# A change to a kernel

A Trainium2 kernel in Tile. Each change is traced through the code before it is run; then its result is given, and at the end why.

## The inputs

From the reference program:

~~~python
D_MODEL = 1024
BATCH = 1
SEQ = 512
DEPTH = 2
MEM_LEN = 256
D_FF = 2816
CONV_CH = 256
CONV_W = 31
SC_CH = 256
SC_W = 3
N_HEADS = 8
HEAD_DIM = 64
ATT_W = N_HEADS * HEAD_DIM
IDX_HEADS = 4
IDX_DIM = 64
TOPK_MAX = 256
Q_BLOCK = 128
ROPE_THETA = 10000.0
XA_HEADS = 4
XA_DIM = D_MODEL // XA_HEADS
MIX_W = CONV_CH + SC_CH + ATT_W
SPLIT_SIZES = (CONV_CH, CONV_CH,
               SC_CH, SC_CH, SC_CH,
               ATT_W, ATT_W, ATT_W,
               IDX_HEADS * IDX_DIM, IDX_DIM, IDX_HEADS)
N_IN = sum(SPLIT_SIZES)
SPLIT_POINTS = tuple(int(v) for v in np.cumsum(SPLIT_SIZES)[:-1])
IDX_SCALE = (IDX_HEADS ** -0.5) * (IDX_DIM ** -0.5)
EPS = 1e-6
MLA_HEADS = 4
MLA_NOPE = 128
MLA_ROPE = 64
MLA_V = 128
MLA_Q_RANK = 384
MLA_KV_RANK = 256
MLA_ROPE_BASE = 10000.0
GLA_HEADS = 4
GLA_DK = 32
GLA_DV = 64
GLA_GATE_RANK = 16
GLA_GATE_NORM = 16.0
GLA_CHUNK = 64
RET_HEADS = 4
RET_DK = 32
RET_DV = 64
RET_CHUNK = 64
RET_ROPE_BASE = 10000.0
D_IN = sum(IN_SIZES)
def setup_inputs(seed=0):
    out = dict(first_inputs(seed))
    for name, value in second_inputs(seed + 1).items():
        if name != "x":
            out[name + "_2"] = value
    return out
def setup_inputs(seed=0):
    import zlib
    import numpy as np
    out = dict(_drawn_inputs(seed))
    spreads = {}
    factors = {'ffn1_norm': 3.982,
     'conf_ln_g': 4.667,
     'conf_ln_b': 3.669,
     'xa_norm': 8.0,
     'mem_norm': 8.0,
     'ffn2_norm': 3.561,
     'final_norm': 3.674,
     'mla_q_norm_2': 6.896,
     'mla_out_norm_2': 9.217,
     'gla_b_gate_2': 8.0,
     'gla_out_norm_2': 21.883,
     'ret_out_norm_2': 33.301,
     'ffn_norm_2': 3.228,
     'ffn_conv_b_2': 4.66,
     'final_norm_2': 21.581}
    for name, (base, spread) in spreads.items():
        noise = np.random.default_rng([zlib.crc32(name.encode()), seed]).standard_normal(out[name].shape)
        drawn = base * np.exp(spread * noise) if base else spread * noise
        out[name] = __import__('jax').numpy.asarray(drawn.astype(out[name].dtype))
    for name, factor in factors.items():
        out[name] = (out[name] * factor).astype(out[name].dtype)
    return out
~~~

## The kernel

This version passes the check below. Parts that the changes do not touch are left out, as marked.

~~~python
from contextlib import ExitStack
from fractions import Fraction
import numpy as np
import concourse.bass as bass
from concourse import mybir
F32 = mybir.dt.float32
F32R = mybir.dt.float32r
I32 = mybir.dt.int32
AF = mybir.ActivationFunctionType
ALU = mybir.AluOpType
P = 128
D, F, S, M = 1024, 2816, 512, 256
# ... lines 13 to 19 left out
LAG = 8.0
# ... lines 21 to 27 left out
def _feat(w, kt=None):
# ... lines 29 to 36 left out
def prep(inp):
# ... lines 38 to 57 left out
    for l in range(DEPTH):
        w = a["w_in"][l]
        head = np.concatenate([w[:, first], np.zeros((D, P - 68), w.dtype)], 1)
        w1.append(_feat(np.concatenate([head, w[:, order]], 1)))
        wv1.append(_tok(w[:, v], 512, 2))
# ... lines 63 to 70 left out
    cq, ckv, kr, gq, gk, gv, gl, gg, rq, rk, rv, rg = [np.arange(off[i], off[i + 1]) for i in range(12)]
    order = np.concatenate([gq, gk, rq, rk, cq, ckv, gg, rg])
# ... lines 73 to 77 left out
    for l in range(DEPTH):
        w = a["w_in_2"][l]
        head = np.concatenate([w[:, first], np.zeros((D, P - 80), w.dtype)], 1)
        w2.append(_feat(np.concatenate([head, w[:, order]], 1)))
        wv2.append(_tok(w[:, np.concatenate([gv, rv])], 512, 2))
        uq.append(_feat(a["mla_w_uq_2"][l][:, np.concatenate([nope, rope])]))
        ukv.append(_feat(a["mla_w_ukv_2"][l][:, kn]))
        uv.append(_tok(a["mla_w_ukv_2"][l][:, kn + 128], 512, 2))
    o["w_in2"], o["w_v2"] = np.stack(w2), np.stack(wv2)
    o["uq"], o["ukv"], o["uv"] = np.stack(uq), np.stack(ukv), np.stack(uv)
    o["w_out2"] = np.stack([_feat(a["w_out_2"][l]) for l in range(DEPTH)])
    o["gla_w"] = np.ascontiguousarray(a["gla_w_gate_2"])
    c = []
    for l in range(DEPTH):
        for n in ("ffn1_norm", "mix_norm", "xa_norm", "mem_norm", "ffn2_norm"):
            c.append(_cols(a[n][l]))
        for t in range(2):
            c.append(a["conf_dw"][l][:, t * P:(t + 1) * P].T)
        c += [_cols(a["conf_dw_b"][l]), _cols(a["conf_ln_g"][l]), _cols(a["conf_ln_b"][l])]
        for t in range(2):
            c.append(a["sc_dw"][l][:, t * P:(t + 1) * P].T)
    c.append(_cols(a["final_norm"]))
    for l in range(DEPTH):
        for n in ("attn_norm", "mla_q_norm", "mla_kv_norm", "mla_out_norm", "gla_b_gate", "gla_out_norm",
                  "ret_out_norm", "ffn_norm"):
            c.append(_cols(a[n + "_2"][l]))
        for t in range(FT):
            c.append(a["ffn_conv_w_2"][l][:, t * P:(t + 1) * P].T)
        c.append(_cols(a["ffn_conv_b_2"][l]))
    c.append(_cols(a["final_norm_2"]))
# ... lines 108 to 111 left out
def consts():
# ... lines 113 to 127 left out
    cm, sm = np.cos(ang), np.sin(ang) * sgn[:, None]
# ... lines 129 to 136 left out
    kd = np.exp(lg[h4][None, :] * (127.0 - r)[:, None])
    cd = np.exp(lg[h4] * 128.0)[:, None]
    bd = (h4[:, None] == (np.arange(256) // 64)[None, :]).astype(f)
    sc = 32.0 ** -0.5
    o["tab"] = np.stack([cm, sm, cr, sr]).astype(f)
    o["c2"] = np.concatenate([dt * sc, qd, kd * sc, cd, bd, half], 1).astype(f)
    lv = []
    for l in range(7):
        s = 1 << l
        i = np.arange(64)
        lv.append((r[:, None] // (2 * s) == (i // s)[None, :]) & (r[:, None] % (2 * s) < s))
    o["lv"] = np.concatenate(lv, 1).astype(np.int32)
    return o
def drain(*gens):
    for g in gens:
        for _ in g:
            pass
# ... lines 154 to 159 left out
def chain(*gens):
    for g in gens:
        yield from g
class Build:
    def __init__(self, tc, ctx, A, dbg):
        self.tc, self.nc, self.A, self.dbg = tc, tc.nc, A, dbg
        nc = tc.nc
        self.cp = ctx.enter_context(tc.tile_pool(name="cp", bufs=1))
        self.wp = ctx.enter_context(tc.tile_pool(name="wp", bufs=2))
        self.xp = ctx.enter_context(tc.tile_pool(name="xp", bufs=KT))
        self.sp = ctx.enter_context(tc.tile_pool(name="sp", bufs=2))
        self.pa = ctx.enter_context(tc.tile_pool(name="pa", bufs=4, space=bass.MemoryType.PSUM))
        self.pb = ctx.enter_context(tc.tile_pool(name="pb", bufs=3, space=bass.MemoryType.PSUM))
# ... lines 173 to 184 left out
        self.one = self.cp.tile([P, P], F32, name="one")
        nc.gpsimd.memset(self.one, 1.0)
# ... lines 187 to 192 left out
    def weave(self, lead, total, *sides, lag=LAG):
        self.done, spent = 0.0, [0.0] * len(sides)
        self.log, self.pin, self.lag = [], None, lag
        for c in lead:
            self.done += c
            self.aside = True
            for i, (g, need) in enumerate(sides):
                while g is not None and spent[i] < need * self.done / total:
                    n = next(g, None)
                    if n is None:
                        break
                    spent[i] += n
            self.aside = False
        self.log = []
    def mm(self, *a, **k):
        i = self.nc.tensor.matmul(*a, **k).ins
        if self.aside:
            self.log.append((self.done, i.name))
        elif self.log:
            while self.log and self.log[0][0] <= self.done - self.lag:
# ... lines 213 to 216 left out
    def constants2(self, pool):
        nc, A = self.nc, self.A
# ... lines 219 to 223 left out
        at = 0
        for n, w in (("dt", 512), ("qd", 128), ("kd", 128), ("cd", 1), ("bd", 256), ("half", 2)):
            setattr(self, n, k2[:, at:at + w])
            at += w
# ... lines 228 to 234 left out
    def wload(self, src, kt, cols=P):
        nc = self.nc
        n = kt * cols
        raw = self.wp.tile([P, 1024], F32, name="raw", bufs=2)
        hi = self.wp.tile([P, 1024], F32R, name="hi")
# ... lines 240 to 255 left out
    def proj(self, out, src, xs):
        kt = len(xs)
        k = 0
        while k < kt:
            c = min(8, kt - k)
            if kt - k > 8:
                c = -(-(kt - k) // -(-(kt - k) // 8))
            hi, lo = self.wload(src[:, k:k + c], c)
            for j in range(c):
                xh, xl = xs[k + j]
                self.mm3(out, hi[:, j], lo[:, j], xh, xl, k + j == 0, k + j == kt - 1)
                yield 0.65 * out.shape[-1] / S
            k += c
    def proj_tok(self, outs, src, xs, cols):
        mm = self.mm
        g, _, ks, _ = src.shape
# ... lines 272 to 283 left out
        return self.xp.tile([P, S], F32R, name="xh"), self.xp.tile([P, S], F32R, name="xl")
    def split(self, t, g=None, to=None):
        nc = self.nc
        h, l = to or self.operand()
        if g is None:
            nc.scalar.activation(h, t, AF.Copy)
            self.last = nc.vector.tensor_tensor(l, t, h.bitcast(F32), op=ALU.subtract)
        else:
            nc.scalar.activation(h, t, AF.Copy, scale=g)
            self.last = nc.vector.scalar_tensor_tensor(l, t, g, h.bitcast(F32), op0=ALU.mult, op1=ALU.subtract)
        return h, l
    def squares(self, tiles, n=S, scale=None):
        nc = self.nc
        acc = self.sp.tile([P, S], F32, name="acc")[:, :n]
        for k, t in enumerate(tiles):
            c = 1.0 if scale is None else scale[:, k:k + 1]
            if k == 0:
                nc.scalar.activation(acc, t, AF.Square, scale=c)
            else:
                sq = self.sp.tile([P, S], F32, name="sq")[:, :n]
                nc.scalar.activation(sq, t, AF.Square, scale=c)
                nc.gpsimd.tensor_tensor(acc, acc, sq, op=ALU.add)
        return acc
    def turn(self, out, hi, lo):
        self.mm(out, hi, self.identr, start=True, stop=False)
        self.mm(out, lo, self.identr, start=False, stop=True)
    def parts(self, r):
        h, l = [self.sp.tile([P, 32], F32R, name="part", bufs=4)[:, :r.shape[-1]] for _ in range(2)]
# ... lines 312 to 314 left out
    def means(self, accs, by=None):
        by = self.one[:, 0:1] if by is None else by
# ... lines 317 to 325 left out
        return self.sp.tile([P, 32], F32, name="tiny", bufs=8)[:, :n]
    def rsqrt(self, v, out):
# ... lines 328 to 330 left out
        for _ in range(3):
# ... lines 332 to 334 left out
    def rstd(self, accs, d, eps, pool=None, name="tiny", by=None):
        pm = self.means(accs, by)
        n = pm.shape[-1]
        v, r = self.tiny(n), self.tiny(n, pool, name)
        self.nc.vector.tensor_scalar(v, pm, 1.0 / d, eps, op0=ALU.mult, op1=ALU.add)
        self.rsqrt(v, r)
        return r
# ... lines 342 to 348 left out
    def wide(self, r, pool=None, name="rstd"):
        n = r.shape[-1] * P
        o = (pool or self.sp).tile([P, n], F32, name=name)
        self.nc.scalar.activation(o, self.spread(r), AF.Copy)
        return o
# ... lines 354 to 362 left out
    def attend(self, sm, jobs, cost, depth=2):
        nc = self.nc
        def first(j):
# ... lines 366 to 368 left out
            p = sm.tile([P, S], F32, name="p", bufs=depth)[:, :w]
            mx = sm.tile([P, 1], F32, name="mx", bufs=depth + 4)
            sums = sm.tile([P, 1], F32, name="sums", bufs=depth + 4)
# ... lines 372 to 374 left out
            ph = sm.tile([P, S], F32R, name="ph", bufs=depth + 1)[:, :w]
            return self.split(p, sums, to=(ph, sm.tile([P, S], F32R, name="pl", bufs=depth + 1)[:, :w]))
        def turned(i, j, p):
# ... lines 378 to 382 left out
            pT = sm.tile([P, S], F32, name="pT", bufs=2)[:, :w]
# ... lines 384 to 388 left out
        def values(j, pT):
            nkb = j["w"] // P
            for m, o in enumerate(j["outs"]()):
                for kb in range(nkb):
                    self.mm(o, j["v"](kb, m), pT[:, kb * P:(kb + 1) * P], start=kb == 0, stop=kb == nkb - 1)
            late = j["done"]()
            if late is not None:
                more.append(late)
        one, two, more = [], [], []
        def step():
            more[:] = [g for g in more if next(g, None) is not None]
            if len(two) > 0:
                values(*two.pop(0))
            if len(one) > depth or (one and i is None):
                k, j, p = one.pop(0)
                two.append((j, turned(k, j, p)))
        for i, j in enumerate(jobs):
            one.append((i, j, first(j)))
# ... lines 407 to 409 left out
        while one or two or more:
# ... lines 411 to 416 left out
    def ffn(self, xs, rs, gu, dn, conv=None, half=True, mid=None):
        nc = self.nc
        with ExitStack() as c:
# ... lines 420 to 422 left out
            for m in range(FT):
                pg, pu = self.ps(), self.ps()
                drain(self.proj(pg, gu[m, 0], xs))
                if m == 0:
                    rs = rs()
                drain(self.proj(pu, gu[m, 1], xs))
# ... lines 429 to 442 left out
                nc.scalar.activation(t1, t1, AF.Silu)
# ... lines 444 to 447 left out
                hs.append(self.split(t2, to=(h, l)))
                if mid is not None and m == 3:
                    with self.tc.issue_after(self.last.ins):
                        mid()
            for m in range(KT):
                py = self.ps()
                drain(self.proj(py, dn[m], hs))
# ... lines 455 to 458 left out
    def norm(self, g, eps=1e-6, tok=None):
        xs = [self.split(self.x[k], g[:, k:k + 1]) for k in range(KT)]
        if tok is None:
            return xs, lambda: self.wide(self.rstd([self.squares(self.x)], D, eps))
        r = self.rstd([self.squares(self.x)], D, eps, tok, "rtok")
        return xs, self.wide(r), r
    def finish(self, g, out, eps=1e-6):
        nc = self.nc
        x = self.x
        acc = self.squares(x[:-1])
# ... lines 469 to 471 left out
        for i in range(ST):
            for t in (acc, sq):
                self.mm(pm[:, i:i + 1], t[:, i * P:(i + 1) * P], self.one[:, 0:1], start=t is acc, stop=t is sq)
# ... lines 475 to 478 left out
        with self.tc.tile_pool(name="fin", bufs=1) as fp:
# ... lines 480 to 490 left out
    def two_norms(self, gf, ga, pool, eps=1e-6):
# ... lines 492 to 495 left out
        xs = [self.split(x[k], gg[:, k:k + 1]) for k in range(KT)]
        a1, a2 = [self.sp.tile([P, S], F32, name="acc") for _ in range(2)]
# ... lines 498 to 510 left out
        def late():
            r = self.wide(r1)
# ... lines 513 to 515 left out
        return xs, self.wide(rtok), rtok, late()
    def proj_group(self, src, xs, fn, g):
        kt = len(xs)
        for n in range(0, src.shape[0], g):
            hi, lo = self.wload(src[n:n + g], g * kt)
            for i in range(g):
                out = self.ps()
                for j, (xh, xl) in enumerate(xs):
                    self.mm3(out, hi[:, i * kt + j], lo[:, i * kt + j], xh, xl, j == 0, j == kt - 1)
                    yield 0.65
                fn(n + i, out)
    def add_proj(self, src, ys, k0):
        def add(m, py):
            self.nc.vector.tensor_tensor(self.x[m], py, self.x[m], op=ALU.add)
        return self.proj_group(src[:, :, k0:k0 + len(ys)], ys, add, 2)
    def trig(self):
        nc, A = self.nc, self.A
        pi = self.sp.tile([P, S], I32, name="sq")
        nc.gpsimd.dma_start(pi, A["pos"].to_broadcast([P, S]))
        r, k = [self.sp.tile([P, S], F32, name="acc") for _ in range(2)]
# ... lines 536 to 543 left out
        for i in range(6):
            u = Fraction(2) ** (-5 - 8 * i)
            q = (rest // u) * u
            parts.append(float(q))
# ... lines 548 to 575 left out
    def mem_stats(self, rp):
        nc, A = self.nc, self.A
# ... lines 578 to 587 left out
        self.mrt = self.rstd([acc], D, 1e-6, self.cp, "mrt")
        self.mrs = self.wide(self.mrt, self.cp, "mrs")
    def mixer1(self, l, g, conf, sc, gmem, rp, kvp):
        nc, A = self.nc, self.A
        dw, dwb, lng, lnb = conf
        with ExitStack() as c:
            mp = c.enter_context(self.tc.tile_pool(name="mix", bufs=1))
# ... lines 595 to 598 left out
            s4 = lambda: mp.tile([P, S], F32, name="s4", bufs=5)
            xs, rs, rtok = self.norm(g, tok=mp)
            W = A["w_in1"][l]
            cosr = mp.tile([P, S], F32, name="cosr")
            sinr = mp.tile([P, S], F32, name="sinr")
# ... lines 604 to 607 left out
            drain(self.proj(p0, W[0], xs))
            nc.vector.tensor_tensor(wr[64:96], p0[64:96], rs[64:96], op=ALU.mult)
            self.rope(tmp, p0, cosr, sinr, [ki[0:64], ki[64:128]], rows=64)
            wtok = mp.tile([P, 16], F32, name="wtok")
# ... lines 612 to 617 left out
            for t in range(2):
                pq = self.ps()
                drain(self.proj(pq, W[1 + t], xs))
                o = s4()
                self.rope(tmp, pq, cosr, sinr, [o])
                qi.append(o)
            sco = [None]
            for b in range(1, 4):
                w = (b + 1) * P
                sb = mp.tile([P, w], F32, name=f"sco{b}")
# ... lines 628 to 642 left out
                sco.append(sb)
            def topk(*blocks):
                for b in blocks:
                    m8 = mp.tile([P, 8], F32, name=f"m8{b}")
                    for _ in range(TOPK // 8):
# ... lines 648 to 652 left out
            for t in range(2):
                pv, pg = self.ps(), self.ps()
                drain(self.proj(pv, W[3 + t], xs))
                drain(self.proj(pg, W[5 + t], xs))
                sg = tmp()
                h = mp.tile([P, S + 30], F32, name=f"ha{t}")
# ... lines 659 to 663 left out
                ha.append(h)
            ya, yb, kk, qq = [], [], [], []
            vt = [mp.tile([P, S], F32, name=f"v{t}") for t in range(4)]
            def conv():
                acc = []
                for t in range(2):
                    ya.append(s4())
                    acc.append(s4())
# ... lines 672 to 693 left out
            def heads():
                for lst, o0, nm in ((kk, 7, "k"), (qq, 11, "q")):
                    for t in range(4):
                        pp = self.ps()
                        yield from self.proj(pp, W[o0 + t], xs)
                        o = mp.tile([P, S], F32, name=f"{nm}{t}")
                        self.rope(tmp, pp, cosr, sinr, [o])
                        lst.append(o)
                pv = [self.ps() for _ in range(4)]
                yield from self.proj_tok(pv, A["w_v1"][l, 0], xs, 512)
                for t in range(4):
                    nc.scalar.activation(vt[t], pv[t], AF.Copy, scale=rtok[:, t:t + 1])
            def short():
                for t in range(2):
                    pc, ph = self.ps(), self.ps()
                    yield from self.proj(pc, W[15 + t], xs)
                    yield from self.proj(ph, W[17 + t], xs)
# ... lines 711 to 720 left out
                    yield from self.proj(pb, W[19 + t], xs)
                    bt = mp.tile([P, S], F32, name=f"bt{t}")
                    nc.vector.tensor_tensor(bt, pb, rs, op=ALU.mult)
                    nc.vector.tensor_tensor(bt, bt, cv, op=ALU.mult)
                    yb.append(bt)
            cv = conv()
            top, top3 = topk(1, 2), topk(3)
            self.weave(chain(heads(), short()), 93, (top, 24), (cv, 63), (top3, 2))
            drain(top, cv)
            c1.close()
            sm = c.enter_context(self.tc.tile_pool(name="mixs", bufs=2))
            yc = [self.operand() for _ in range(4)]
            jobs = []
            po = {}
            def job(qb, h):
# ... lines 736 to 744 left out
                def done():
                    if h % 2:
                        o = po[qb, hp]
                        self.split(o, to=(yc[hp][0][:, cs], yc[hp][1][:, cs]))
                return dict(w=w, scores=scores, scale=0.125, mask=sco[qb] if qb else self.caus[:, 384:],
                            v=lambda kb, m: vt[kb][:, h * 64:(h + 1) * 64], outs=outs, done=done)
            kT = kvp.tile([P, KT, M], F32, name="kT")
            vm = kvp.tile([P, MT, D], F32, name="vm")
            att = lambda qbs: self.attend(sm, [job(qb, h) for qb in qbs for h in range(8)], lambda j: j["w"] / P)
            def swish():
                pm = self.ps(S, "b")
                for t in range(2):
                    self.mm(pm, self.one, ya[t], start=t == 0, stop=t == 1)
                for t in range(2):
                    nc.vector.scalar_tensor_tensor(ya[t], pm, -1.0 / 256, ya[t], op0=ALU.mult, op1=ALU.add)
                sq = self.squares(ya)
                yield 3.0
                r = self.parts(self.rstd([sq], 256, 1e-5))
                yield 3.0
                r = self.spread(r)
                for t in range(2):
                    nc.vector.tensor_tensor(ya[t], ya[t], r, op=ALU.mult)
                    nc.scalar.activation(ya[t], ya[t], AF.Silu, bias=lnb[:, t:t + 1], scale=lng[:, t:t + 1])
                yab.extend(self.split(y) for y in ya + yb)
                yield 3.0
            yab = []
            att1, ln = att((0, 1, 2)), swish()
            self.weave(self.mem_kv(l, gmem, rp, mp, kT, vm), 42, (att1, 44), (ln, 20), (top3, 20))
            drain(ln, top3)
            att2 = chain(att1, att((3,)))
            self.weave(self.add_proj(A["w_out1"][l], yab, 0), 21, (att2, 36))
            drain(att2)
            for _ in self.add_proj(A["w_out1"][l], yc, 4):
                pass
        return kT, vm
    def mem_kv(self, l, g, rp, mp, kT, vm):
        nc, A = self.nc, self.A
        ms = []
        for k in range(KT):
            t = rp.tile([P, M], F32, name="mraw", bufs=1)
            nc.sync.dma_start(t, A["memT"][k * P:(k + 1) * P])
            h = mp.tile([P, M], F32R, name="mh", bufs=KT)
            lo = mp.tile([P, M], F32R, name="ml", bufs=KT)
            ms.append(self.split(t, g[:, k:k + 1], to=(h, lo)))
        for n in range(KT):
            pk = self.ps(M)
            yield from self.proj(pk, A["xa_k"][l, n], ms)
            nc.vector.tensor_tensor(kT[:, n], pk, self.mrs, op=ALU.mult)
        for n in range(2):
            pv = [self.ps() for _ in range(MT)]
            yield from self.proj_tok(pv, A["xa_v"][l, n], ms, 512)
            for t in range(MT):
                nc.scalar.activation(vm[:, t, n * 512:(n + 1) * 512], pv[t], AF.Copy, scale=self.mrt[:, t:t + 1])
    def cross(self, l, g, kT, vm):
        nc, A = self.nc, self.A
        with ExitStack() as c:
            qp = c.enter_context(self.tc.tile_pool(name="xq", bufs=1))
            tp = c.enter_context(self.tc.tile_pool(name="xt", bufs=6))
            sm = c.enter_context(self.tc.tile_pool(name="xs", bufs=2))
# ... lines 804 to 807 left out
            def queries(n0, n1):
                for n in range(n0, n1):
                    pq = self.ps()
                    yield from self.proj(pq, A["xa_q"][l, n], xs)
                    t = qp.tile([P, S], F32, name=f"xq{n}")
                    nc.vector.tensor_tensor(t, pq, rs, op=ALU.mult)
                    q.append(t)
            ys = [None] * 8
            yp = c.enter_context(self.tc.tile_pool(name="xy", bufs=1))
            def job(h, qb):
                cs = slice(qb * P, (qb + 1) * P)
                if qb == 0:
                    for m in range(2):
                        ys[2 * h + m] = (yp.tile([P, S], F32R, name=f"yh{2 * h + m}"),
                                         yp.tile([P, S], F32R, name=f"yl{2 * h + m}"))
# ... lines 823 to 826 left out
                def outs():
                    t = self.ps(256) if qb % 2 else self.po.tile([P, 512], F32, name="po")
                    po.extend([t[:, :P], t[:, P:2 * P]])
                    return po
                def done():
                    for m in range(2):
                        y = ys[2 * h + m]
                        self.split(po[m], to=(y[0][:, cs], y[1][:, cs]))
                return dict(w=M, scores=scores, scale=0.0625, mask=self.caus[:, :M],
                            v=lambda kb, m: vm[:, kb, h * 256 + m * P:h * 256 + (m + 1) * P], outs=outs, done=done)
            drain(queries(0, 2))
            att = self.attend(sm, [job(h, qb) for h in range(4) for qb in range(4)], lambda j: 1.0)
            self.weave(queries(2, 8), 31.2, (att, 11))
            self.weave(self.add_proj(A["xa_o"][l], ys[:4], 0), 21, (att, 4))
            drain(att)
            drain(self.add_proj(A["xa_o"][l], ys[4:], 4))
    def linear(self, sm, mp, at, qe, kd, vt, v0, dec, res, nm):
# ... lines 844 to 853 stand in the diff
                self.mm(pu[:, 256 * (c - c0):256 * (c - c0 + 1)], kt[:, c], vt[c][:, v0:v0 + 256],
                        start=True, stop=True)
            nc.vector.tensor_tensor(u[:, c0:c0 + n], pu.rearrange("p (c v) -> p c v", v=256),
                                    self.bd[:, None].to_broadcast([P, n, 256]), op=ALU.mult)
# ... lines 858 to 864 stand in the diff
            po = self.ps(2 * P, "b").rearrange("p (i t) -> p i t", t=P)
            for i in range(2):
                if c:
                    self.mm(po[:, i], u[:, c - 1, i * P:(i + 1) * P], qe[:, cs], start=True, stop=False,
                            skip_group_check=True)
                for s in range(2):
                    h = 2 * i + s
                    self.mm(po[64 * s:64 * s + 64, i], vt[c][:, v0 + 64 * h:v0 + 64 * h + 64], a[:, h],
                            start=c == 0, stop=True, skip_group_check=True)
# ... lines 874 to 880 stand in the diff
            for i in range(2):
                t = self.sp.tile([P, S], F32, name="acc" if i else "sq")
                nc.scalar.activation(t, o[:, i], AF.Square)
                sq.append(t)
            yield 1.0
        rs = self.parts(self.rstd(sq, 64, 1e-6, by=self.half))
        yield 4.0
        for k, (o, g, gate, out, at) in enumerate(ins):
            for i in range(2):
                rp = self.ps(S, "b")
                rb = [self.sp.tile([P, S], F32, name="sq").bitcast(F32R) for _ in range(2)]
                for t, u in zip(rb, rs):
                    c0 = 16 * k + 8 * i
                    nc.vector.tensor_copy(t.rearrange("p (c e) -> p c e", e=64),
                                          u[:, c0:c0 + 8][:, :, None].to_broadcast([P, 8, 64]))
                yield 1.5
# ... lines 897 to 905 stand in the diff
        gqn, gkvn, gmo, gb, ggo, gro = par
        ys = [None] * 8
        ch = lambda t: t.rearrange("p (c t) -> p c t", t=P)
        with ExitStack() as cx:
            op = cx.enter_context(self.tc.tile_pool(name="m2", bufs=1))
            W = A["w_in2"][l]
            lat = lambda: op.tile([P, S], F32, name="lat", bufs=10)
            kr = op.tile([P, S], F32, name="kr")
# ... lines 914 to 919 stand in the diff
                yield from self.proj(p, W[n], xs)
                fn(p, out)
                return out
            with ExitStack() as ci:
                mp = ci.enter_context(self.tc.tile_pool(name="m2i", bufs=1))
                tp = ci.enter_context(self.tc.tile_pool(name="m2t", bufs=6))
                sm = ci.enter_context(self.tc.tile_pool(name="m2s", bufs=2))
                tmp = lambda: tp.tile([P, S + 2], F32, name="t")[:, :S]
                new = lambda nm, *w: mp.tile([P, *(w or (S,))], F32, name=nm)
                def tables(i, by):
                    cos, sin = tmp(), tmp()
                    nc.sync.dma_start(cos, A["tab"][i])
                    nc.sync.dma_start(sin, A["tab"][i + 1])
# ... lines 933 to 940 stand in the diff
                drain(self.proj(p0, W[0], xs))
                nc.vector.tensor_tensor(gl[64:96], p0[64:96], rs[64:96], op=ALU.mult)
                self.rope(tmp, p0, cos, sin, [kr[0:64], kr[64:128]], rows=64)
                gq = get(one(1, early[:, 0], lambda p, o: nc.vector.scalar_tensor_tensor(
                    o, p, 32.0 ** -0.5, rs, op0=ALU.mult, op1=ALU.mult)))
                wg = new("wg", P)
                nc.sync.dma_start(wg[64:80], A["gla_w"][l])
                pz = self.ps(S, "b")
                self.mm(pz, wg[64:80], gl[64:80], start=True, stop=True)
                z, e = tmp(), tmp()
                nc.vector.tensor_scalar(z, pz, gb, None, op0=ALU.add)
                nc.vector.scalar_tensor_tensor(e, z, -1.0, z, op0=ALU.mult, op1=ALU.min)
                nc.scalar.activation(e, e, AF.Exp)
                nc.scalar.activation(e, e, AF.Ln, bias=self.one[:, 0:1])
                nc.vector.scalar_tensor_tensor(z, z, 0.0, e, op0=ALU.min, op1=ALU.subtract)
                b = new("b")
                for c in range(4):
# ... lines 958 to 968 stand in the diff
                    for t in range(2):
                        ckv.append((yield from one(8 + t, lat(), mul)))
                def heads():
# ... lines 972 to 996 stand in the diff
                            trig.extend(tables(0, rq1))
                        o = lat()
                        if t < 4:
                            nc.vector.tensor_tensor(o, p, rq1, op=ALU.mult)
                            qn.append(o)
                        else:
                            self.rope(tmp, p, *trig, [o])
                            qr.append(o)
                    def key(t, p):
                        o = lat()
                        nc.vector.tensor_tensor(o, p, rkv, op=ALU.mult)
                        kn.append(o)
                    yield from self.proj_group(A["uq"][l], qs, query, 2)
                    rkv = self.wide(rkt)
                    yield from self.proj_group(A["ukv"][l], kvs, key, 4)
                    pv = [self.ps() for _ in range(4)]
                    yield from self.proj_tok(pv, A["uv"][l, 0], kvs, 512)
                    for t in range(4):
                        nc.scalar.activation(mv[t], pv[t], AF.Copy, scale=rkt[:, t:t + 1])
                def retention():
                    nc.gpsimd.tensor_tensor(ch(rqd), ch(rq), self.qd[:, None].to_broadcast([P, 4, P]), op=ALU.mult)
                    def at(c):
                        cs = slice(c * P, (c + 1) * P)
                        a = tmp()
                        for h in range(4):
                            hs = slice(32 * h, 32 * h + 32)
                            pt = self.ps(P, "b")
                            self.mm(pt, rk[hs, cs], rq[hs, cs], start=True, stop=True)
                            nc.vector.tensor_tensor(a[:, h * P:(h + 1) * P], pt, self.dt[:, h * P:(h + 1) * P],
                                                    op=ALU.mult)
                            yield 0.4
                        return ch(a)
                    def kd(t):
                        pt = self.ps(3 * P, "b").rearrange("p (c t) -> p c t", t=P)
# ... lines 1031 to 1037 stand in the diff
                def gated():
                    qk = tmp()
                    nc.gpsimd.tensor_tensor(qk, gq, gk, op=ALU.mult)
                    def ready(lv):
                        s = 1 << lv
                        nb = S // (2 * s)
                        two = lambda t: t.rearrange("p (n t) -> p n t", t=2 * s)
                        d = tmp()
                        lo_, hi_ = two(b)[:, :, :s], two(b)[:, :, s:]
                        cm = two(b)[:, :, s - 1:s].to_broadcast([P, nb, s])
                        nc.vector.tensor_tensor(two(d)[:, :, :s], cm, lo_, op=ALU.subtract)
                        nc.vector.tensor_tensor(two(d)[:, :, s:], hi_, cm, op=ALU.subtract)
                        nc.scalar.activation(d, d, AF.Exp, scale=0.0625)
                        lk, lq = tmp(), lq4[lv % 2]
                        for h in range(4):
                            hs = slice(32 * h, 32 * h + 32)
                            r4 = lambda t: t[hs].rearrange("p (c n t) -> p c n t", c=4, t=2 * s)[:, :, :, s:]
                            nc.gpsimd.tensor_tensor(lq[hs, :, h].rearrange("p c (n t) -> p c n t", t=s), r4(gq),
# ... lines 1056 to 1064 left out
                    ad = sm.tile([P, 16], F32, name="ad")
# ... lines 1066 to 1071 left out
                    for lv in range(7):
                        s = 1 << lv
                        if lv < 6:
                            lks.append(ready(lv + 1))
                        mk = self.lv[:, None, 64 * lv:64 * lv + 64].to_broadcast([P, 4, 64])
                        for c in range(4):
                            cs = slice(c * P, (c + 1) * P)
                            pt = self.ps(256, "b")
                            self.mm(pt, lks[lv][:, cs], lq4[lv % 2][:, c].rearrange("p h t -> p (h t)"),
# ... lines 1081 to 1083 left out
                                mk.rearrange("p h (n t) -> p h n t", t=s),
                                pt.rearrange("p (h n t) -> p h n t", h=4, t=s))
                            yield 1.0
                    ex, dl = tmp(), tmp()
                    nc.scalar.activation(ex, b, AF.Exp, scale=0.0625)
                    nc.vector.tensor_copy(ends, ch(ex)[:, :, P - 1])
                    nc.gpsimd.tensor_tensor(gqd, gq, ex, op=ALU.mult)
                    nc.vector.tensor_tensor(ch(dl), ch(b)[:, :, P - 1:].to_broadcast([P, 4, P]), ch(b),
                                            op=ALU.subtract)
                    nc.scalar.activation(dl, dl, AF.Exp, scale=0.0625)
                    nc.gpsimd.tensor_tensor(kdl, gk, dl, op=ALU.mult)
                def gated_out():
                    def at(c):
                        return al[:, :, c]
                        yield
                    def kd(t):
                        pt = self.ps(3 * P, "b").rearrange("p (c t) -> p c t", t=P)
# ... lines 1101 to 1118 stand in the diff
                sq = self.squares([o])
                yield 1
                r = self.parts(self.rstd([sq], 128, 1e-6))
                yield 1
                r = self.spread(r)
                nc.vector.tensor_tensor(o, o, r, op=ALU.mult)
                ys[h] = self.split(o, gmo[:, h:h + 1])
            def job(h, qb):
                r0 = 64 * (h % 2)
                w = (qb + 1) * P
                cs = slice(qb * P, w)
                po = []
                def scores(ps):
                    self.mm(ps, qn[h][:, cs], kn[h][:, :w], start=True, stop=False, skip_group_check=True)
                    self.mm(ps, qr[h // 2][r0:r0 + 64, cs], kr[r0:r0 + 64, :w], start=False, stop=True,
                                     skip_group_check=True)
                def outs():
                    po.append(self.ps(P))
                    return po
                def done():
                    if qb == 0:
                        os[h] = sm.tile([P, S], F32, name="o")
                    o = os[h]
                    nc.scalar.activation(o[:, cs], po[0], AF.Copy)
                    if qb == 3:
                        return norm(h, o)
# ... lines 1145 to 1151 stand in the diff
    nc = tc.nc
    with ExitStack() as ctx:
        B = Build(tc, ctx, A, dbg)
        x = B.x
        c1 = ExitStack()
        rp = c1.enter_context(tc.tile_pool(name="rope", bufs=1))
        B.cos = rp.tile([P, S], F32, name="cos")
        B.sin = rp.tile([P, S], F32, name="sin")
        def tables():
            B.constants()
            B.trig()
            B.mem_stats(rp)
        for l in range(DEPTH):
            g1, gm, gx, gmem, g2 = [B.take(8) for _ in range(5)]
            dw, dwb, lng, lnb, sc = B.take(62), B.take(2), B.take(2), B.take(2), B.take(6)
            xs, rs = B.norm(g1)
            B.ffn(xs, rs, A["ffn1_gu"][l], A["ffn1_d"][l], mid=tables if l == 0 else None)
            B.probe(f"a{l}", x)
            with tc.tile_pool(name="kv", bufs=1) as kvp:
# ... lines 1171 to 1175 left out
            if l == DEPTH - 1:
                c1.close()
                B.constants2(ctx.enter_context(tc.tile_pool(name="c2", bufs=1)))
# ... lines 1179 to 1181 left out
        for l in range(DEPTH):
            ga, gqn, gkvn, gmo, gb, ggo, gro, gn = [B.take(n) for n in (8, 3, 2, 4, 1, 2, 2, 8)]
            cw, cb = B.take(66), B.take(22)
            late = iter(())
            if l == 0:
                xs, rs, rtok, late = B.two_norms(gf, ga, B.c2)
            else:
                xs, rs, rtok = B.norm(ga, tok=B.c2)
            B.mixer2(l, xs, rs, rtok, (gqn, gkvn, gmo, gb, ggo, gro), late)
# ... lines 1191 to 1196 left out
def kernel(**inputs):
    import concourse.bacc as _bacc
    import concourse.tile as _tile
    from concourse.bass_utils import run_bass_kernel_spmd as _run
    arrays = {f"in_{n}_dram": np.ascontiguousarray(v) for n, v in prep(inputs).items()}
    nc = _bacc.Bacc("TRN2", target_bir_lowering=False, num_devices=1)
    A = {n[3:-5]: nc.dram_tensor(n, v.shape, mybir.dt.from_np(v.dtype), kind="ExternalInput").ap()
         for n, v in arrays.items()}
# ... lines 1205 to 1209 left out
~~~

## The check

Each version is built for the chip and then run in the instruction-level simulator with its race detector on. The run must end, and the outputs must be finite and agree with the reference within bounds. A version can fail by a data race, a semaphore race, a deadlock, NaN or inf, wrong values, a read of memory that it has not written, or a refusal by the build. The simulator fills memory that was never written with NaN and refuses most reads of bytes that still belong to an earlier tile. Tile gives a tile its slot at its first write; tiles of one tag take their slots in the order in which the code first writes them, while other ready work may be reordered; a deadlock over slots is found when the kernel is built.

## Change 1, to the kernel above

~~~diff
--- before.py
+++ after.py
@@ -844,10 +844,11 @@
         nc = self.nc
         o = mp.tile([P, 2, S], F32, name="lo" + nm)
         res.append(o)
-        kt = sm.tile([P, 3, P], F32, name="kt" + nm, bufs=1)
+        a = yield from at(0)
+        kt = sm.tile([P, 3, P], F32, name="kt", bufs=1)
         kd(kt)
         yield 3.0
-        u = sm.tile([P, 3, 256], F32, name="u" + nm, bufs=1)
+        u = sm.tile([P, 3, 256], F32, name="u", bufs=1)
         for c0, n in ((0, 2), (2, 1)):
             pu = self.ps(256 * n, "b")
             for c in range(c0, c0 + n):
@@ -858,7 +859,6 @@
             yield 1.5
         for c in (1, 2):
             nc.vector.scalar_tensor_tensor(u[:, c], u[:, c - 1], dec(c), u[:, c], op0=ALU.mult, op1=ALU.add)
-        a = yield from at(0)
         for c in range(4):
             cs = slice(c * P, (c + 1) * P)
             ahead = (yield from at(c + 1)) if c < 3 else None
@@ -874,7 +874,7 @@
             nc.scalar.activation(o[:, :, cs], po, AF.Copy)
             a = ahead
             yield 1.5
-    def heads_out(self, ins):
+    def heads_out(self, ins, room):
         nc = self.nc
         sq = []
         for o, _, _, _, _ in ins:
@@ -897,9 +897,9 @@
                 for c in range(ST):
                     self.turn(rp[:, c * P:(c + 1) * P], *[t[:, c * P:(c + 1) * P] for t in rb])
                 nc.vector.tensor_tensor(o[:, i], o[:, i], rp, op=ALU.mult)
-                nc.vector.scalar_tensor_tensor(o[:, i], o[:, i], g[:, i:i + 1], gate[:, i], op0=ALU.mult,
+                nc.vector.scalar_tensor_tensor(o[:, i], o[:, i], g[:, i:i + 1], gate()[:, i], op0=ALU.mult,
                                                op1=ALU.mult)
-                out[at + i] = self.split(o[:, i])
+                out[at + i] = self.split(o[:, i], to=room())
                 yield 0.5
     def mixer2(self, l, xs, rs, rtok, par, late=()):
         nc, A = self.nc, self.A
@@ -914,6 +914,7 @@
             m4 = op.tile([P, 4, S], F32, name="m4")
             mv = [m4[:, t] for t in range(4)]
             qn, qr, kn = [], [], []
+            gate, ro, go = {}, [], []
             mul = lambda p, o: nc.vector.tensor_tensor(o, p, rs, op=ALU.mult)
             def one(n, out, fn):
                 p = self.ps()
@@ -933,8 +934,13 @@
                     nc.vector.tensor_tensor(cos, cos, by, op=ALU.mult)
                     nc.vector.tensor_tensor(sin, sin, by, op=ALU.mult)
                     return cos, sin
-                early = new("early", 6, S)
-                nc.gpsimd.memset(early[:, 2:], 0.0)
+                early = new("early", 2, S)
+                pair = lambda: mp.tile([P, 2, S], F32, name="pair", bufs=5)
+                lq4 = []
+                for _ in range(2):
+                    t = pair()
+                    nc.gpsimd.memset(t, 0.0)
+                    lq4.append(t.rearrange("p a (c h t) -> p (a c) h t", c=2, h=4))
                 cos, sin = tables(0, rs)
                 gl = tmp()
                 p0 = self.ps()
@@ -958,11 +964,10 @@
                     cs = slice(c * P, (c + 1) * P)
                     nc.vector.tensor_tensor_scan(b[:, cs], self.one, z[:, cs], 0.0, op0=ALU.mult, op1=ALU.add)
                 gk = get(one(2, early[:, 1], mul))
-                lq4 = [early[:, i:i + 2].rearrange("p a (c h t) -> p (a c) h t", c=2, h=4) for i in (2, 4)]
                 tr = new("tri", 3, S)
                 rq, rk, rqd = tr[:, 0], tr[:, 1], tr[:, 2]
                 vt = [new(f"v{t}") for t in range(4)]
-                cq, ckv, gate, low_rank = [], [], {}, []
+                cq, ckv = [], []
                 def low():
                     for t in range(3):
                         cq.append((yield from one(5 + t, lat(), mul)))
@@ -972,25 +977,18 @@
                     cosr, sinr = tables(2, rs)
                     for n, o in ((3, rq), (4, rk)):
                         yield from one(n, o, lambda p, o: self.rope(tmp, p, cosr, sinr, [o]))
+                def values():
                     pv = [self.ps() for _ in range(4)]
                     yield from self.proj_tok(pv, A["w_v2"][l, 0], xs, 512)
                     for t in range(4):
                         nc.scalar.activation(vt[t], pv[t], AF.Copy, scale=rtok[:, t:t + 1])
-                def gates():
-                    for i in (1, 0):
-                        gt = new(f"gate{i}", 2, S)
-                        for t in range(2):
-                            yield from one(10 + 2 * i + t, gt[:, t], mul)
-                            if i and t:
-                                rkt = self.rstd([akv], 256, 1e-6, sm, "rkt")
-                                rq1 = self.wide(self.rstd([aq], 384, 1e-6))
-                                low_rank.extend((rkt, rq1))
-                        nc.scalar.activation(gt, gt, AF.Silu)
-                        gate[i] = gt
                 def up():
-                    rkt, rq1 = low_rank
-                    qs = [self.split(cq[t], gqn[:, t:t + 1]) for t in range(3)]
-                    kvs = [self.split(ckv[t], gkvn[:, t:t + 1]) for t in range(2)]
+                    aq, akv = self.squares(cq), self.squares(ckv)
+                    rkt = self.rstd([akv], 256, 1e-6, sm, "rkt")
+                    rq1 = self.wide(self.rstd([aq], 384, 1e-6))
+                    halves = lambda t: (t[:, 0].bitcast(F32R), t[:, 1].bitcast(F32R))
+                    qs = [self.split(cq[t], gqn[:, t:t + 1], to=halves(pair())) for t in range(3)]
+                    kvs = [self.split(ckv[t], gkvn[:, t:t + 1], to=halves(pair())) for t in range(2)]
                     trig = []
                     def query(t, p):
                         if t == 3:
@@ -1031,7 +1029,7 @@
                         for c in range(3):
                             self.mm(pt[:, c], rk[:, c * P:(c + 1) * P], self.ident, start=True, stop=True)
                         nc.vector.tensor_tensor(t, pt, self.kd[:, None].to_broadcast([P, 3, P]), op=ALU.mult)
-                    yield from self.linear(sm, mp, at, rqd, kd, vt, 256, lambda c: self.cd, ro, "r")
+                    yield from self.linear(sm, op, at, rqd, kd, vt, 256, lambda c: self.cd, ro, "r")
                 al = new("al", 4, 4, P)
                 gs = new("gs", 2, S)
                 gqd, kdl, ends = gs[:, 0], gs[:, 1], new("ends", 4)
@@ -1101,18 +1099,15 @@
                         for c in range(3):
                             self.mm(pt[:, c], kdl[:, c * P:(c + 1) * P], self.ident, start=True, stop=True)
                         nc.scalar.activation(t, pt, AF.Copy)
-                    yield from self.linear(sm, mp, at, gqd, kd, vt, 0, lambda c: ends[:, c:c + 1], go, "g")
-                ro, go = [], []
+                    yield from self.linear(sm, op, at, gqd, kd, vt, 0, lambda c: ends[:, c:c + 1], go, "g")
                 levels, ret, gla = gated(), retention(), gated_out()
-                self.weave(heads(), 31, (levels, 23))
-                self.weave(low(), 26, (levels, 17), (ret, 16), (late, 9))
+                self.weave(heads(), 10.5, (levels, 9))
+                self.weave(low(), 26, (levels, 17), (late, 9))
+                self.weave(values(), 20.5, (levels, 14), (ret, 4.5))
                 drain(levels, late)
-                aq, akv = self.squares(cq), self.squares(ckv)
-                self.weave(gates(), 21, (ret, 2), (gla, 12))
-                drain(ret, gla)
-                side = self.heads_out([(ro[0], gro, gate[1], ys, 6), (go[0], ggo, gate[0], ys, 4)])
-                self.weave(up(), 23, (side, 14))
-                drain(side)
+                lin = chain(ret, gla)
+                self.weave(up(), 23, (lin, 22))
+                drain(lin)
             sm = cx.enter_context(self.tc.tile_pool(name="m2a", bufs=2))
             os = {}
             def norm(h, o):
@@ -1145,7 +1140,18 @@
                 return dict(w=w, scores=scores, scale=192.0 ** -0.5, mask=self.caus[:, 384 - P * qb:],
                             v=lambda kb, m: mv[kb][:, h * P:(h + 1) * P], outs=outs, done=done)
             att = self.attend(sm, [job(h, qb) for h in range(4) for qb in range(4)], lambda j: j["w"] / P, 3)
-            self.weave(self.add_proj(A["w_out2"][l], ys[4:], 4), 21, (att, 64), lag=0.0)
+            def gates():
+                for i in (1, 0):
+                    gt = sm.tile([P, 2, S], F32, name=f"gate{i}", bufs=1)
+                    for t in range(2):
+                        yield from one(10 + 2 * i + t, gt[:, t], mul)
+                    nc.scalar.activation(gt, gt, AF.Silu)
+                    gate[i] = gt
+            side = self.heads_out([(ro[0], gro, lambda: gate[1], ys, 6), (go[0], ggo, lambda: gate[0], ys, 4)],
+                                  lambda: [sm.tile([P, S], F32R, name=n, bufs=4) for n in ("yh", "yl")])
+            self.weave(gates(), 21, (att, 30), (side, 10))
+            drain(side)
+            self.weave(self.add_proj(A["w_out2"][l], ys[4:], 4), 21, (att, 34), lag=0.0)
             drain(att)
             drain(self.add_proj(A["w_out2"][l], ys[0:4], 0))
 def body(tc, A, out, dbg=None):
~~~

### Trace

1. The diff, in order.
- `linear`: `at(0)` moves ahead of `kt`; `kt`/`u` lose their per-branch tags (sm, one slot each).
- `heads_out`: takes `room`; `gate` becomes a call; the split goes to `room()`.
- `mixer2`: `gate, ro, go` move to the outer scope. `early` shrinks from 6 to 2 rows, and tag `pair` (5 slots of [P,2,S]) holds `lq4`, then `qs`/`kvs`.
- `heads` is split into `heads` and `values`; the old `gates` goes; `up` computes `aq`, `akv`, `rkt`, `rq1`.
- `lo` tiles move from `mp` to `op` (m2).
- The weaves are regrouped; `gates` and `heads_out` now run beside attention, with `gate0/1`, `yh`, `yl` in pool m2a.

2. `vt` in `values`. Can retention read `vt` before it is written? `vt[t]` is written only after `proj_tok` ends. Retention beside it has need 4.5 over 20.5. Its yields are 4 x 0.4 = 1.6 from `at(0)`, then 3.0 after `kd(kt)`, giving 4.6; the next trip would read `vt[c]`. That trip needs 4.5*done/20.5 > 4.6, so done > 20.96. The yields of `proj_tok` are left out, but 0.65 per product and 8 x 4 products give 20.8. The totals agree: the old heads weave was 31 = 2 x 5.2 + 20.8 less rounding, and mem_kv's 42 is 20.8 + 20.8. At 20.8 the bound is 4.566, below 4.6. Retention stops just short, which explains moving `at(0)` first.

3. Inputs of retention before `values`. `rq` and `rk` are written in `heads`, a finished weave; `rqd` is written at the start of `retention`. `gqd`, `kdl`, `ends`, `al` come from `gated`, ended by `drain(levels, late)` before `chain(ret, gla)` can reach `gla`. Closed.

4. One slot for `kt` and `u`. Can gated_out's tile be written while retention's is live? `chain(ret, gla)` exhausts `ret` first. Retention's last `u[:, c - 1]` read, at c = 3, precedes gla's `kt` and `u` in code, so each wait points backwards.

5. Tag `t` (6 slots). Retention's `a` now lives from `values` into `up`. In `values`: `lk` current, `lk` next, `d` and `a` make four, plus whatever the left-out lines 1056 to 1064 take; the old low weave ran levels beside retention, with `a` and `ahead` possible. In `up`: `trig` two, `a` and `ahead` two, plus rope's temporaries, which are taken and dropped inside one `query` call. The old heads weave had `cosr`, `sinr`, `qk` and one `lk` beside rope: also four plus rope. `gated_out`'s `at` takes none. The count does not rise at the printed peaks.

6. Tag `pair`. Two `lq4` tiles, three `qs`, two `kvs`: seven over five slots. The first five fit. The sixth and seventh wait for `lq4`, last read by the level 6 matmuls, which `drain(levels, late)` puts earlier in code. Both `lq4` tiles are zeroed whole by `memset` before partial writes. `t[:, 0].bitcast(F32R)` is written as F32R by `split`, with the same [P, S] shape as an operand; both halves are covered before `proj_group` reads them.

7. Tag `rstd`, presumably two slots of `sp`. `rs` must survive to `gates()`, since `mul` reads it. Layer 0's `late` has its own `wide(r1)`, drained before `up`. Then `rq1` takes the second slot. `rkv = self.wide(rkt)` is a third tile, but stands after `proj_group(A["uq"]...)`, whose queries are the last readers of `rq1`. Live set: `rs` plus one. The wait closes on an earlier reader.

8. Gates against `heads_out`. Can `gate()` be called too soon? Each `one` costs 8 x 0.65 = 5.2; `gate[1]` is set when the lead resumes after done = 10.4. Side yields 1, 1, 4 (spent 6), then 1.5 (7.5); the first `gate()` call needs 10*done/21 > 7.5, done > 15.75. `gate[1]` exists. Middle trip: 8.0, then 9.5 after done > 16.8. At done > 19.95 the second half of `gate[1]` is read and spent is 10. The next trip needs done > 21, while the lead ends at 20.8. `gate[0]` is set before the lead stops, and `drain(side)` reads it afterwards. No KeyError.

9. Tags `acc`/`sq` (2 slots) shared by side and attention's `norm`. Side holds two `acc` from spent 1 to the rstd at spent 2, done > 4.2. Could `norm`'s `squares` fall between and close a cycle through the means? With depth 3, job 3's values come at i = 7 and its `norm` starts at i = 8, after job costs 1+2+3+4 twice = 20. At 30/21 per unit that is done = 14. The exact yields of `attend` are left out, but the printed cost function is `j["w"] / P`. By done 14 the side's `acc` tiles have been read. `norm` squares one tile only, so it takes no `sq`; the side's `rb` pair keeps both `sq` slots alone.

10. Tag `part` (4 slots). Side's two live to its end; head 0's `norm` takes two more. Head 1's starts at i = 12, after 30 units; the weave offers at most 29.7 before the last trip, and that trip is i = 11. `drain(side)` then frees the first two. Four at most.

11. Operands `xh`/`xl` (8 slots). `xs` now lives until the last gate projection, yet head 0's `norm` calls `self.split(o, gmo...)`, a ninth operand, at i = 10 (after 23 units, done about 16). Its write waits for `xs[0]`, whose last reader is in projection 11. Is there a cycle? That projection needs weights, a `pa` bank and `xs`; none comes from `ys[0]`, first read in the final `add_proj`. With `lag` 8 a lead matmul follows aside matmuls of done at most about 12.8, none of which reads `ys[0]`. Tile `o` has two slots and head 2's first write is at i = 12, after the gates. Other ready work may pass the waiting copy, so this costs time only. `heads_out`'s own outputs avoid these slots through `yh`/`yl`, four tiles in four slots.

12. PSUM. `gates` holds one `pa` bank across yields, as `add_proj` did beside attention. Side writes and reads `rp` with no yield between, and takes its slot at the first `turn`. Gate outputs leave PSUM through VectorE; the Silu is SBUF to SBUF. No GpSimd operand touches PSUM, as the Trainium skill's PSUM page requires.

13. Space and names. Inner phase: -8192 (early) -8192 (gates) +20480 (pair) -4608 (kt, u) = -512 bytes. The attention pool gains 8 + 16 KiB, reaching about 54 KiB, under the inner pools' roughly 70 KiB that close first; `op`'s extra 8 KiB was already in `mp`. `sm` in `gates` and `room` is looked up when they run, after rebinding to m2a. `ro[0]` and `go[0]` are read after `drain(lin)`, and their tiles in `op` survive `ci`.

14. Weighing. The riskiest new access is the ninth operand in step 11, closed by `ys[0]` having no reader until `drain(self.add_proj(A["w_out2"][l], ys[0:4], 0))`. Next is the narrow `vt` margin of step 2, closed by 4.566 < 4.6. Remaining doubt lies in left-out yields. The forecast is a pass.

Verdict before the run: it passes the check (chance of passing: 79 in 100).

### Result

The version passed the check.

## Why change 1 passed

A near version deadlocked:

~~~text
DeadlockException: Deadlock detected!
Tile xh_18745 (needed by I-18747, InstActivation from kernel.py::292) is waiting for a slot of tag 'xh' (without tag= or offset=, a tile's tag is its name) of pool 'xp' (bufs=8); all of that tag's slots are held by xh_17787, xh_17791, xh_17795, xh_17799, xh_17803, xh_17807, xh_17811, xh_17815.
Tile hi_18866 (needed by I-18869, InstActivation from kernel.py::247) is waiting for a slot of tag 'hi' (without tag= or offset=, a tile's tag is its name) of pool 'wp' (bufs=2); all of that tag's slots are held by hi_18766, hi_18815.
[cut]
~~~

From that version to this one (the hunks that bear on the fault; 4 others are left out):

~~~diff
--- before.py
+++ after.py
@@ -845,8 +845,9 @@
         o = mp.tile([P, 2, S], F32, name="lo" + nm)
         res.append(o)
-        kt = sm.tile([P, 3, P], F32, name="kt" + nm, bufs=1)
+        a = yield from at(0)
+        kt = sm.tile([P, 3, P], F32, name="kt", bufs=1)
         kd(kt)
         yield 3.0
-        u = sm.tile([P, 3, 256], F32, name="u" + nm, bufs=1)
+        u = sm.tile([P, 3, 256], F32, name="u", bufs=1)
         for c0, n in ((0, 2), (2, 1)):
             pu = self.ps(256 * n, "b")
@@ -859,5 +860,4 @@
         for c in (1, 2):
             nc.vector.scalar_tensor_tensor(u[:, c], u[:, c - 1], dec(c), u[:, c], op0=ALU.mult, op1=ALU.add)
-        a = yield from at(0)
         for c in range(4):
             cs = slice(c * P, (c + 1) * P)
@@ -935,6 +935,11 @@
                     nc.vector.tensor_tensor(sin, sin, by, op=ALU.mult)
                     return cos, sin
-                early = new("early", 6, S)
-                nc.gpsimd.memset(early[:, 2:], 0.0)
+                early = new("early", 2, S)
+                pair = lambda: mp.tile([P, 2, S], F32, name="pair", bufs=5)
+                lq4 = []
+                for _ in range(2):
+                    t = pair()
+                    nc.gpsimd.memset(t, 0.0)
+                    lq4.append(t.rearrange("p a (c h t) -> p (a c) h t", c=2, h=4))
                 cos, sin = tables(0, rs)
                 gl = tmp()
@@ -983,6 +987,7 @@
                     rkt = self.rstd([akv], 256, 1e-6, sm, "rkt")
                     rq1 = self.wide(self.rstd([aq], 384, 1e-6))
-                    qs = [self.split(cq[t], gqn[:, t:t + 1]) for t in range(3)]
-                    kvs = [self.split(ckv[t], gkvn[:, t:t + 1]) for t in range(2)]
+                    halves = lambda t: (t[:, 0].bitcast(F32R), t[:, 1].bitcast(F32R))
+                    qs = [self.split(cq[t], gqn[:, t:t + 1], to=halves(pair())) for t in range(3)]
+                    kvs = [self.split(ckv[t], gkvn[:, t:t + 1], to=halves(pair())) for t in range(2)]
                     trig = []
                     def query(t, p):
@@ -1099,8 +1104,9 @@
                 self.weave(heads(), 10.5, (levels, 9))
                 self.weave(low(), 26, (levels, 17), (late, 9))
-                self.weave(values(), 20.5, (levels, 14), (ret, 8))
+                self.weave(values(), 20.5, (levels, 14), (ret, 4.5))
                 drain(levels, late)
-                self.weave(up(), 23, (ret, 10), (gla, 12))
-                drain(ret, gla)
+                lin = chain(ret, gla)
+                self.weave(up(), 23, (lin, 22))
+                drain(lin)
             sm = cx.enter_context(self.tc.tile_pool(name="m2a", bufs=2))
             os = {}
~~~

The easiest break was `qs`. `gates()` now runs beside attention, so `xs` keeps all eight `xh` slots until then, and `up` must split `cq` and `ckv` before it.

The near version wrote `qs = [self.split(cq[t], gqn[:, t:t + 1]) for t in range(3)]`, taking tiles from `operand()`. The message shows `xh_18745` waiting while eight earlier `xh` tiles, spaced by four, hold the tag. They are likely `xs`. Five splits at that spacing end just before `hi_18766`, so `hi_18766` and `hi_18815` are likely the first two `uq` loads and `hi_18866` the third. Their products need `qs`, which needs an `xs` slot, which only the gate projections free. Those need `hi` slots, which tiles of one tag take in code order. Here `to=halves(pair())` keeps the splits out of `xp`; the `pair` slots to be reused belong to `lq4`, read earlier. The kernel before the change ran `gates()` ahead of `up`.

The deciding rule, slots in order of first write, comes from the check's text. The near version also let `ret` reach `vt` once done passed 7.69 (need 8, spent 3.0), before `values` writes it; not run to that fault. Need 4.5 with `at(0)` first prevents it.

The trace in hindsight. The forecast was right. Step 6 closed the access that mattered, the `pair` slots, though without naming that `qs` in `xh` would have deadlocked; step 11 did see that `xs` holds every `xh` slot until the last gate projection. Recounted: 4.566 against 4.6 in step 2, 15.75 in step 8 and minus 512 bytes in step 13 all hold. Steps 2, 5 and 9 lean on left-out lines, for the yields of `proj_tok`, the temporaries of `rope` and the yields of `attend`. The pass settles those doubts for the simulator, and the ninth operand of step 11 too; the chip was not run.

To carry over. When a projection is moved later, its input tiles hold their slots longer: list every tile of the same tag first written in between, and check whether its readers hold the weight slots that the moved projection needs.
